# A change to a kernel

A Trainium2 kernel in Tile. Each change is traced through the code before it is run; then its result is given, and at the end why.

## The inputs

From the reference program:

~~~python
D_MODEL = 1024
BATCH = 1
SEQ = 256
DEPTH = 2
N_MIXERS = 4
GROUP_WIDTH = D_MODEL // N_MIXERS
HEAD_DIM = 64
N_GROUP_HEADS = GROUP_WIDTH // HEAD_DIM
D_FF = 4 * D_MODEL
N_MOD = 6
RMS_EPS = 1e-6
NEG_INF = -1e30
ROPE_THETA = 500000.0
ROPE_DIM = HEAD_DIM // 4
CONV_WIDTH = 3
CMP_BLOCK = 32
CMP_STRIDE = 16
CMP_HIDDEN = 2 * HEAD_DIM
SLC_BLOCK = 64
N_SLC = 16
N_INIT_BLOCKS = 1
N_LOCAL_BLOCKS = 2
FORCE_BONUS = 1e4
WINDOW = 512
Q_BLOCK = 128
N_BRANCH = 3
GLA_DK = HEAD_DIM // 2
GLA_DV = HEAD_DIM
GLA_RANK = 16
GLA_TAU = 16.0
GLA_CHUNK = 64
GMLP_CHUNK = 128
GMLP_DIM = GROUP_WIDTH // N_GROUP_HEADS
SPLIT_SIZES = (
    GROUP_WIDTH, GROUP_WIDTH, GROUP_WIDTH,
    GROUP_WIDTH, 2 * N_BRANCH * HEAD_DIM, N_BRANCH * N_GROUP_HEADS,
    N_GROUP_HEADS * GLA_DK, N_GROUP_HEADS * GLA_DK,
    N_GROUP_HEADS * GLA_DV, N_GROUP_HEADS * GLA_DV, GLA_RANK,
    GROUP_WIDTH, GROUP_WIDTH,
)
D_IN_PROJ = sum(SPLIT_SIZES)
N_EVEN = (DEPTH + 1) // 2
N_ODD = DEPTH // 2
def setup_inputs(seed=0):
    out = dict(first_inputs(seed))
    for name, value in second_inputs(seed + 1).items():
        if name != "x":
            out[name + "_2"] = value
    return out
def setup_inputs(seed=0):
    import zlib
    import numpy as np
    out = dict(_drawn_inputs(seed))
    spreads = {}
    factors = {'cmp_pos': 3.625,
     'gdn_a_log_2': 4.105,
     'gdn_dt_bias_2': 3.112,
     'gdn_norm_2': 6.528,
     'sb_q_norm_2': 8.0,
     'sb_k_norm_2': 8.0}
    for name, (base, spread) in spreads.items():
        noise = np.random.default_rng([zlib.crc32(name.encode()), seed]).standard_normal(out[name].shape)
        drawn = base * np.exp(spread * noise) if base else spread * noise
        out[name] = __import__('jax').numpy.asarray(drawn.astype(out[name].dtype))
    for name, factor in factors.items():
        out[name] = (out[name] * factor).astype(out[name].dtype)
    return out
~~~

## The kernel

This version passes the check below. Parts that the changes do not touch are left out, as marked.

~~~python
from contextlib import ExitStack
import numpy as np
import concourse.bass as bass
import concourse.tile as tile
from concourse import mybir
from concourse._compat import with_exitstack
F32 = mybir.dt.float32
F32R = mybir.dt.float32r
BF16 = mybir.dt.bfloat16
I32 = mybir.dt.int32
AF = mybir.ActivationFunctionType
ALU = mybir.AluOpType
AX = mybir.AxisListType
D = 1024
S = 256
KD = 8
EPS = 1e-6
NEG = -1e30
HYB_PER = 22
TWO_PI = 2.0 * np.pi
def _consts():
    p = np.arange(128)
    r, c = p[:, None], p[None, :]
    same = (r // 64) == (c // 64)
# ... lines 25 to 57 left out
    first = {k: np.ascontiguousarray(v, dtype=np.float32).reshape(128, -1) for k, v in out.items()}
    out = {}
    out["negtri"] = np.where(r >= c, -1.0, 0.0)
    out["strict"] = r < c
    for lv in range(6):
        b = 1 << lv
        m = (r // (2 * b) == c // (2 * b)) & (r // b % 2 == 0) & (c // b % 2 == 1)
        out[f"mt{lv}"] = m
        if lv == 0:
            out["m0"] = m.T
    out["mneg_st"] = np.where(r >= c, NEG, 0.0)
# ... lines 69 to 73 left out
    out["rsin"] = np.sin(ang.astype(np.float32))
    dt = t[None, :] - p[:, None]
    for h in range(4):
        lg = np.log1p(-(2.0 ** (-5.0 - h)))
        out[f"dec{h}"] = np.where(dt >= 0, np.exp(np.maximum(dt, 0) * lg), 0.0) / 16.0
    second = {k: np.ascontiguousarray(v, dtype=np.float32).reshape(128, -1) for k, v in out.items()}
    return first, second
def _lay(d):
    off, o = {}, 0
    for k, v in d.items():
        off[k] = (o, v.shape[1])
        o += v.shape[1]
    return off, o, np.concatenate(list(d.values()), axis=1)
_C1, _C2 = _consts()
_OFF1, _N1, _ARR1 = _lay(_C1)
_OFF2, _N2, _ARR2 = _lay(_C2)
LATER = 100
ORDER1 = (6, 7, 4, 5, 0, 1, 2, 3)
PACE = (0.0, 0.0, 0.0)
FILL = (2.5, 2.5, 2.5)
W_BUFS, MW_BUFS, HL_BUFS, U_BUFS, H_BUFS = 4, 4, 3, 35, 34
class Prog:
    def __init__(self, ctx, tc, t, stop=99):
        self.tc, self.nc, self.t, self.stop = tc, tc.nc, t, stop
        P = bass.MemoryType.PSUM
        self.cst = ctx.enter_context(tc.tile_pool(name="cst", bufs=1))
        self.wp = ctx.enter_context(tc.tile_pool(name="wp", bufs=W_BUFS))
        self.mwp = ctx.enter_context(tc.tile_pool(name="mwp", bufs=MW_BUFS))
        self.hlp = ctx.enter_context(tc.tile_pool(name="hlp", bufs=HL_BUFS))
        self.up = ctx.enter_context(tc.tile_pool(name="up", bufs=1))
        self.sp = ctx.enter_context(tc.tile_pool(name="sp", bufs=1))
        self.psA = ctx.enter_context(tc.tile_pool(name="psA", bufs=2, space=P))
        self.psM = ctx.enter_context(tc.tile_pool(name="psM", bufs=1, space=P))
        self.psX = ctx.enter_context(tc.tile_pool(name="psX", bufs=3, space=P))
        self.n = 0
        self.queue, self.pace, self.due = [], 0.0, 0.0
    def nm(self, s):
        self.n += 1
        return f"{s}{self.n}"
    def U(self, *shape, dt=F32, s="u"):
        if int(np.prod(shape)) <= 260:
            return self.up.tile([128, *shape], dt, name=self.nm(s), tag="h", bufs=H_BUFS)
        return self.up.tile([128, *shape], dt, name=self.nm(s), tag="u", bufs=U_BUFS)
    def C(self, *shape, dt=F32, s="c", p=128):
        return self.cst.tile([p, *shape], dt, name=self.nm(s))
    def V(self, *shape, dt=F32, s="v", bufs=8):
        return self.sp.tile([128, *shape], dt, name=self.nm(s), tag=f"v{int(np.prod(shape))}", bufs=bufs)
    def A(self, *shape):
        return self.psA.tile([128, *shape], F32, name=self.nm("pa"), tag="pa")
    def X(self, *shape):
        return self.psX.tile([128, *shape], F32, name=self.nm("px"), tag="px")
    def O(self, *shape):
        return self.psX.tile([128, *shape], F32, name=self.nm("po"), tag="po", bufs=2)
    def c1(self, k):
        o, n = _OFF1[k]
        return self.con1[:, o:o + n]
    def c2(self, k):
        return self.con2[k]
    def load2(self, *groups):
        self.con2 = {}
        for g in groups:
            o = _OFF2[g[0]][0]
            n = sum(_OFF2[k][1] for k in g)
            c = self.U(n, s="con")
            self.nc.gpsimd.dma_start(c, self.t["const2"][:, o:o + n])
            for k in g:
                self.con2[k] = c[:, _OFF2[k][0] - o:_OFF2[k][0] - o + _OFF2[k][1]]
    def act(self, out, in_, func, **kw):
        return self.nc.scalar.activation(out=out, in_=in_, func=func, **kw)
    def copy(self, out, in_):
        return self.nc.scalar.copy(out, in_)
    def tt(self, out, a, b, op, e=None):
        return (e or self.nc.vector).tensor_tensor(out=out, in0=a, in1=b, op=op)
    def mul(self, out, a, b):
        return self.tt(out, a, b, ALU.mult)
    def add(self, out, a, b):
        return self.tt(out, a, b, ALU.add)
    def sub(self, out, a, b):
        return self.tt(out, a, b, ALU.subtract)
    def ts(self, out, a, s1, op0, s2=None, op1=None, e=None):
        kw = {} if op1 is None else {"op1": op1}
        return (e or self.nc.vector).tensor_scalar(out=out, in0=a, scalar1=s1, scalar2=s2, op0=op0, **kw)
    def stt(self, out, a, s, b, op0, op1, e=None):
        return (e or self.nc.vector).scalar_tensor_tensor(out=out, in0=a, scalar=s, in1=b, op0=op0, op1=op1)
    def mm(self, out, lhsT, rhs, start=True, stop=True):
        return self.nc.tensor.matmul(out, lhsT=lhsT, rhs=rhs, start=start, stop=stop, skip_group_check=True)
    def tr(self, out, in_):
        return self.nc.tensor.transpose(out, in_, self.c1("ident"))
    def zero(self, t):
        self.nc.gpsimd.memset(t, 0.0)
        return t
    def bc(self, a, k):
        return a[:, None, :].to_broadcast([128, k, a.shape[-1]])
    def rsqrt(self, out, in_, scale, eps=None):
        self.act(out, in_, AF.Ln, scale=scale, bias=self.eps)
        self.act(out, out, AF.Exp, scale=-0.5)
    def sigmoid(self, out, in_):
        self.ts(out, in_, -40.0, ALU.max)
        self.act(out, out, AF.Exp, scale=-1.0)
        self.act(out, out, AF.Ln, bias=1.0)
        self.act(out, out, AF.Exp, scale=-1.0)
    def split(self, src, hi, lo):
        self.copy(hi, src)
        self.sub(lo, src, hi.bitcast(F32))
    def load(self, ap, n):
        w = self.wp.tile([128, 2048], F32, name=self.nm("w"), tag="w")
        ins = self.nc.sync.dma_start(w[:, :n], ap)
        self.due += self.pace
        self.last_load = ins
        while self.due >= 1.0:
            self.due -= 1.0
            self.mod_step()
        return w[:, :n]
    def mod_step(self):
        if self.queue:
            with self.tc.issue_after(getattr(self.last_load, "ins", self.last_load)), self.later(LATER):
                if next(self.queue[0], 0) == 0:
                    self.queue.pop(0)
    def load_split(self, ap, nk, n):
        w = self.load(ap, nk * n)
        parts = []
        hk = (nk + 1) // 2
        for a, b in ((0, hk), (hk, nk)):
            h = self.hlp.tile([128, 1024], F32R, name=self.nm("wh"), tag="wh")
            l = self.hlp.tile([128, 1024], F32R, name=self.nm("wl"), tag="wl")
            c = slice(0, (b - a) * n)
            self.split(w[:, a * n:b * n], h[:, c], l[:, c])
            parts += [(h[:, k * n:k * n + n], l[:, k * n:k * n + n]) for k in range(b - a)]
        return parts
    def mm3(self, out, wh, wl, xh, xl, first, last):
        self.mm(out, wh, xh, first, False)
        self.mm(out, wh, xl, False, False)
        self.mm(out, wl, xh, False, last)
    def chunk_a(self, ap, nk, nt, xs, order=None):
        w = self.load_split(ap, nk, nt * 128)
        ps = self.A(nt, S)
        order = order or range(nk)
        for i, k in enumerate(order):
            for n in range(nt):
                c = slice(n * 128, (n + 1) * 128)
                self.mm3(ps[:, n], w[k][0][:, c], w[k][1][:, c], *xs[k], i == 0 and n == 0, i == nk - 1 and n == nt - 1)
        return ps
    def deep_a(self, aps, nk, xs):
        ps = self.A(S)
        for i, ap in enumerate(aps):
            w = self.load_split(ap, nk, 128)
            for k in range(nk):
                self.mm3(ps, *w[k], *xs[i * nk + k], i + k == 0,
                         i == len(aps) - 1 and k == nk - 1)
        return ps
    def chunk_b(self, aps, nk, nc_, xs):
        ps = [self.A(nc_) for _ in range(2)]
        for i, ap in enumerate(aps):
# ... lines 227 to 236 left out
    def silu_c(self, ap):
        c = self.V(KD)
        self.nc.gpsimd.dma_start(c, ap)
        s = self.V(KD)
        self.sigmoid(s, c)
        self.mul(c, c, s)
        rep = self.C(KD, 32)
        self.copy(rep, c[:, :, None].to_broadcast([128, KD, 32]))
        return rep
    def mod(self, crep, wap, v, bias, out):
        ps = self.psM.tile([128, 512], F32, name=self.nm("pm"), tag="pm")
        for k in range(KD):
            w = self.mwp.tile([128, 1024], F32, name=self.nm("mw"), tag="mw")
# ... lines 250 to 253 left out
            if k < KD - 1:
                yield 1
        row = self.V(512, s="row", bufs=2)
        self.copy(row, ps)
        ab = self.V(2, KD, s="ab")
        for k in range(2):
# ... lines 260 to 263 left out
        self.add(ab[:, 0], ab[:, 0], ab[:, 1])
        self.add(out, ab[:, 0], bias)
    def sums(self, parts, src, **kw):
        q = self.U(S, s="sq")
        self.act(q, src, AF.Square, **kw)
        self.running(parts, q)
    def running(self, parts, q):
        if len(parts) == 2:
            self.add(parts[0], parts[0], parts[1])
            parts.pop()
        parts.append(q)
    def psum_of(self, accs):
        ps = self.X(S)
        for i, a in enumerate(accs):
            self.mm(ps, self.ones, a, i == 0, i == len(accs) - 1)
        return ps
    def rstd(self, accs, n):
        ps = self.psum_of(accs)
        r = self.U(S, s="rstd")
        self.rsqrt(r, ps, 1.0 / n)
        return r
    def norm_mod(self, r, scale, shift):
        hs = []
        for c in range(4):
            x = self.x[:, 2 * c:2 * c + 2]
            h = self.U(2, S, s="h")
            self.mul(h, x, self.bc(r, 2))
            for j in range(2):
                k = 2 * c + j
                self.act(h[:, j], h[:, j], AF.Identity, scale=scale[:, k:k + 1], bias=shift[:, k:k + 1])
            hi = self.U(2, S, dt=F32R, s="hh")
            lo = self.U(2, S, dt=F32R, s="hl")
            self.split(h, hi, lo)
            hs += [(hi[:, j], lo[:, j]) for j in range(2)]
        return hs
    def split_u(self, src):
        hi = self.U(2, S, dt=F32R, s="oh")
        lo = self.U(2, S, dt=F32R, s="ol")
        self.split(src, hi, lo)
        return [(hi[:, j], lo[:, j]) for j in range(2)]
    def start(self):
        nc, t = self.nc, self.t
        self.con1 = self.C(_N1, s="con1")
        nc.sync.dma_start(self.con1, t["const1"])
        self.x = self.C(KD, S, s="x")
        nc.sync.dma_start(self.x, t["x"])
        self.eps = self.C(1, s="eps")
        nc.vector.memset(self.eps, EPS)
        self.ones = self.C(128, s="ones")
        nc.vector.memset(self.ones, 1.0)
        self.identb = self.C(128, dt=BF16, s="identb")
        nc.vector.tensor_copy(self.identb, self.c1("ident"))
        self.mqk = self.C(128, dt=BF16, s="mqk")
        nc.vector.tensor_copy(self.mqk, self.c1("mneg_qk"))
    def rope_tables(self):
        nc = self.nc
        pi = self.U(S, dt=I32, s="pos")
        nc.gpsimd.dma_start(pi, self.t["pos"])
        pf = self.U(S, s="posf")
        nc.vector.tensor_copy(pf, pi)
        self.rc = self.C(2, S, s="rope")
        a = self.U(2, S, s="ang")
        self.ts(a[:, 1], pf, self.c1("invf"), ALU.mult)
        self.ts(a[:, 0], a[:, 1], float(np.pi / 2), ALU.add)
        k = self.U(2, S, s="angk")
        self.ts(k, a, float(1.0 / TWO_PI), ALU.mult)
        self.ts(k, k, 12582912.0, ALU.add)
        self.ts(k, k, -12582912.0, ALU.add)
        c1 = np.float32(6.28125)
        c2 = np.float32(TWO_PI - 6.28125)
        c2 = np.frombuffer((np.frombuffer(c2.tobytes(), np.uint32) & np.uint32(0xFFFFF000)).tobytes(), np.float32)[0]
        c3 = float(TWO_PI - float(c1) - float(c2))
        for cc in (float(c1), float(c2), c3):
            self.stt(a, k, -cc, a, ALU.mult, ALU.add)
        lim = 3.1415925
        self.ts(a, a, lim, ALU.min, -lim, ALU.max)
        self.act(self.rc, a, AF.Sin)
        self.rcos, self.rsin = self.rc[:, 0], self.rc[:, 1]
    def weave(self, fill, *gens):
        gens = list(gens)
        due = 0.0
        while gens:
            gens = [g for g in gens if next(g, 0) is None]
            due += fill
            while due >= 1.0:
                due -= 1.0
                self.mod_step()
    def vec(self, ap, n, tag):
        v = self.sp.tile([128, n], F32, name=self.nm("vec"), tag=tag, bufs=2)
        self.nc.gpsimd.dma_start(v, ap)
        return v
    def block1_vecs(self, l):
        t = self.t
        v = {}
        vec = self.vec(t["vec1"][l], 94, "vec1")
        o = 0
        for k, n in (("norm", 32), ("bmod", 48), ("conv", 6), ("gain", 8)):
            v[k] = vec[:, o:o + n]
            o += n
        return v
    def mods(self, blk, l, which, v):
        w = self.t[f"wmod{blk}"][l]
        if "m" not in v:
            v["done"] = set()
            v["m"] = self.sp.tile([128, 6, KD], F32, name=self.nm("mods"), tag="mods", bufs=2)
            v["s"] = self.sp.tile([128, 6, KD], F32, name=self.nm("modsc"), tag="modsc", bufs=2)
# ... lines 370 to 380 left out
    def mod_of(self, v, i, kind="m"):
        while i not in v["done"]:
            if next(self.queue[0], 0) == 0:
                self.queue.pop(0)
        return v[kind][:, i]
    def drain(self):
        while self.queue:
            for _ in self.queue.pop(0):
                pass
    def zeros1(self):
        z = {}
        for k, sh in (("kz0", (2, S)), ("kz1", (2, S)), ("z0", (16, 32)), ("z1", (16, 32)), ("Kbd", (2, 128)),
                      ("Vbd", (256,)), ("pc", (2, 128)), ("lrT", (S,)), ("w2b", (128,)),
                      ("qz0", (4, 128)), ("qz1", (4, 128)), ("kdz", (4, 128)), ("qiz", (4, 128))):
            z[k] = self.zero(self.U(*sh, s=k))
        self.nc.gpsimd.memset(z["lrT"][:17], 1.0)
        return z
    def mixer1(self, l, v, hs, z):
        R = {}
        self.mix_out = [None] * 8
        self.weave(FILL[l], self.proj1(l, hs, R), self.nsa(l, R, z, v), self.gla(l, R, z, v), self.gmlp(l, R, v),
                   self.conv3(R, v))
# ... lines 403 to 421 left out
        ps = self.chunk_a(wi[6], 8, 2, hs)
# ... lines 423 to 445 left out
    def group(self, m, o, v):
        acc = self.U(2, S)
        self.act(acc, o, AF.Square)
        r = self.rstd([acc[:, 0], acc[:, 1]], 256)
        for j in range(2):
            self.stt(o[:, j], o[:, j], v["gain"][:, 2 * m + j:2 * m + j + 1], r, ALU.mult, ALU.mult)
        self.mix_out[2 * m:2 * m + 2] = self.split_u(o)
    def nsa(self, l, R, z, v):
        nc, t = self.nc, self.t
        while "tm" not in R:
            yield
        q, kw, tm = R["q"], R["kw"], R["tm"]
        gates = [tm[tt][0][:, 0:12] for tt in range(2)]
        vsw = [[tm[tt][0][:, 28 + 64 * b:92 + 64 * b] for b in range(2)] for tt in range(2)]
        kr = kw[:, 0]
        pr = self.X(2, S)
        self.mm(pr, self.c1("rot"), q)
        pk = self.X(S)
        self.mm(pk, self.c1("rot"), kr)
        qr = self.U(2, S, s="qr")
        t1 = self.U(2, S)
        self.mul(t1, pr, self.bc(self.rsin, 2))
        self.mul(qr, q, self.bc(self.rcos, 2))
        self.add(qr, qr, t1)
        t2 = self.U(2, S)
        self.mul(t2[:, 0], pk, self.rsin)
# ... lines 472 to 475 left out
        self.mm(psw, self.c1("swap"), krr)
        self.copy(z["kz0"][0:64, 0], krr[0:64])
        nc.vector.tensor_copy(z["kz1"][64:128, 1], krr[64:128])
        self.copy(z["kz0"][64:128, 1], psw[64:128])
        nc.vector.tensor_copy(z["kz1"][0:64, 0], psw[0:64])
        yield
        g = self.V(2, 12, s="gate")
        for tt in range(2):
            self.ts(g[:, tt], gates[tt], -40.0, ALU.max)
        self.act(g, g, AF.Exp, scale=-1.0)
        self.ts(g, g, 1.0, ALU.add)
        nc.vector.reciprocal(out=g, in_=g)
        g3 = g.rearrange("p t (h b) -> p t h b", b=3)
        po = self.O(2, S)
        n = 0
        comp = self.nsa_cmp(l, q, kw, z, g3, R)
        next(comp)
        yield
        for tt in range(2):
            nk = tt + 1
            for p in range(2):
                for b in range(2):
                    ps = self.X(2, nk * 128)
                    self.mm(ps, qr[:, p, tt * 128:(tt + 1) * 128], z[f"kz{b}"][:, :, 0:nk * 128], True, False)
                    self.mm(ps[:, :, tt * 128:nk * 128], self.identb, self.bc(self.mqk, 2), False, True)
                    m = self.V(2, s="m2", bufs=16)
                    nc.vector.tensor_reduce(out=m, in_=ps, axis=AX.X, op=ALU.max)
                    self.ts(m, m, -0.125, ALU.mult)
                    pe = self.U(2, nk * 128)
                    sm = self.V(2, s="s2", bufs=16)
                    for h in range(2):
                        self.act(pe[:, h], ps[:, h], AF.Exp, scale=0.125, bias=m[:, h:h + 1], accum_out=sm[:, h:h + 1])
                    nc.vector.reciprocal(out=sm, in_=sm)
                    self.mul(sm, sm, g3[:, tt, 2 * p:2 * p + 2, 1 + b])
                    for h in range(2):
                        self.ts(pe[:, h], pe[:, h], sm[:, h:h + 1], ALU.mult)
                    pt = self.X(nk, 2, 128)
                    for st in range(nk):
                        for h in range(2):
                            self.tr(pt[:, st, h], pe[:, h, st * 128:(st + 1) * 128])
                    pts = self.U(nk, 2, 128)
                    if b:
                        self.copy(pts, pt)
                    else:
                        nc.vector.tensor_copy(pts, pt)
                    for st in range(nk):
                        for h in range(2):
                            self.mm(po[64 * h:64 * h + 64, p, tt * 128:(tt + 1) * 128], vsw[st][b],
                                    pts[:, st, h], n == 0 and st == 0, False)
                    n += 1
                    next(comp, 0)
                    yield
        for _ in comp:
            yield
        for p in range(2):
            for tt in range(2):
                self.mm(po[:, p, tt * 128:(tt + 1) * 128], z["Vbd"][:, 128 * p:128 * p + 128], R["pcT"][:, tt],
                        False, p == 1 and tt == 1)
        o = self.U(2, S, s="nsa")
        self.copy(o, po)
        self.group(1, o, v)
    def nsa_cmp(self, l, q, kw, z, g3, R):
        nc, t = self.nc, self.t
        w1 = [self.load(t["cw1"][l, j], 2048).rearrange("p (a n) -> p a n", a=16) for j in range(2)]
        cw = self.sp.tile([128, 224], F32, name=self.nm("cw"), tag="cw", bufs=1)
# ... lines 541 to 543 left out
        for j in range(2):
            pos = cw[:, 192 + 16 * j:208 + 16 * j]
            for par in range(2):
                rows = slice(64 * par, 64 * par + 64)
                src = kw[:, 1] if par == j else psc
                win = bass.AP(tensor=src.tensor, offset=src[rows].offset + par,
                              ap=[list(src[rows].ap[0]), [2, 16], [16, 15]])
                self.add(z[f"z{j}"][rows, :, 0:15], win, pos[rows, :, None].to_broadcast([64, 16, 15]))
        yield
        pre = self.X(128)
# ... lines 554 to 559 left out
        pres = self.U(128)
        self.copy(pres, pre)
        ph = self.X(256)
        self.mm(ph, pres, self.c1("sel"))
# ... lines 564 to 580 left out
        for tt in range(2):
# ... lines 582 to 586 left out
        for tt in range(2):
# ... lines 588 to 594 left out
        sm = self.V(8, s="sm")
        nc.vector.tensor_reduce(out=sm, in_=ce, axis=AX.X, op=ALU.add)
        nc.vector.reciprocal(out=sm, in_=sm)
        self.mul(sm.rearrange("p (t h) -> p t h", t=2), sm.rearrange("p (t h) -> p t h", t=2), g3[:, :, :, 0])
        for tt in range(2):
# ... lines 600 to 604 left out
        for tt in range(2):
# ... lines 606 to 608 left out
    def gla(self, l, R, z, gv):
# ... lines 610 to 616 left out
        lv = [self.U(256, s="lv") for _ in range(2)]
        for tt in range(2):
# ... lines 619 to 621 left out
        for tt in range(2):
            self.tr(pl[0:16, tt * 128:(tt + 1) * 128], lr[tt])
        self.copy(z["lrT"][0:16, :], pl[0:16, :])
        px = self.X(2, 128)
        for tt in range(2):
# ... lines 627 to 629 left out
        self.act(a, a, AF.Exp, scale=-1.0)
        self.act(a, a, AF.Ln, bias=1.0)
        la = self.U(2, 128)
        self.stt(la, px, 0.0, a, ALU.min, ALU.subtract)
        yield
        pb = self.X(S)
        for tt in range(2):
            self.mm(pb[:, tt * 128:(tt + 1) * 128], la[:, tt], self.c1("tri16"))
        b = self.U(4, 64, s="b")
        self.copy(b.rearrange("p n t -> p (n t)"), pb)
        d1 = self.U(4, 64)
        d4 = self.U(4, 64)
        self.sub(d1, b, b[:, :, 32:33].to_broadcast([128, 4, 64]))
        self.sub(d4, b[:, :, 63:64].to_broadcast([128, 4, 64]), b)
        e1, e2, e3 = self.U(4, 64), self.U(4, 64), self.U(4, 64)
        self.act(e2, d1, AF.Exp, scale=-1.0)
        self.act(e1, d1, AF.Exp)
        self.act(e3, b, AF.Exp)
        self.act(d4, d4, AF.Exp)
        sc = 32.0 ** -0.5
        yield
        while "lqk" not in R:
            yield
        lqk = R["lqk"]
# ... lines 654 to 657 left out
        for tt in range(2):
            for h in range(4):
                rows = slice(32 * h, 32 * h + 32)
                cols = slice(tt * 128, tt * 128 + 128)
                self.stt(z[f"qz{tt}"][rows, h], qf[rows, cols], sc, f(e1)[rows, cols], ALU.mult, ALU.mult)
        for n in range(4):
            cols = slice(n * 64, n * 64 + 64)
            o = (n % 2) * 64
            self.stt(z["qiz"][:, n, o:o + 64], qf[:, cols], sc, e3[:, n], ALU.mult, ALU.mult)
        yield
        kd = self.U(S)
        self.mul(kd, kf, f(d4))
        pkd = self.X(2, 128)
        for tt in range(2):
            self.tr(pkd[:, tt], kd[:, tt * 128:(tt + 1) * 128])
        for n in range(3):
            rows = slice((n % 2) * 64, (n % 2) * 64 + 64)
            self.copy(z["kdz"][rows, n], pkd[rows, n // 2])
        po = self.O(2, S)
        state = None
        first = True
        sts = []
        for n in range(3):
            pkv = self.X(256)
            self.mm(pkv, z["kdz"][:, n], lv[n // 2])
            s = self.U(256, s="st")
            self.mul(s, pkv, self.c1("bd"))
            if state is not None:
                self.stt(s, state, e3[:, n, 63:64], s, ALU.mult, ALU.add)
            state = s
            sts.append(s)
            yield
        for tt in range(2):
            pa = self.X(4, 128)
            self.mm(pa, ke[:, tt * 128:(tt + 1) * 128], z[f"qz{tt}"])
            at = self.U(4, 128, s="at")
            self.mul(at, pa, self.bc(self.c1("tri"), 4))
            for h in range(4):
                p, o = h // 2, 64 * (h % 2)
                self.mm(po[o:o + 64, p, tt * 128:(tt + 1) * 128], lv[tt][:, 64 * h:64 * h + 64], at[:, h],
                        tt == 0 and h < 2, False)
            yield
        for n in range(1, 4):
            for p in range(2):
                self.mm(po[:, p, (n // 2) * 128:(n // 2) * 128 + 128], sts[n - 1][:, 128 * p:128 * p + 128],
                        z["qiz"][:, n], False, n == 3 and p == 1)
        sq = self.U(2, S)
        self.act(sq, po, AF.Square)
        pn = self.X(2, S)
        self.mm(pn, self.c1("blk64"), sq)
        r = self.U(2, S)
        self.rsqrt(r, pn, 1.0 / 64)
        while "lg" not in R:
            yield
        lg = R["lg"]
        sg = self.U(2, S)
        self.sigmoid(sg, lg)
        self.mul(lg, lg, sg)
        self.mul(r, r, po)
        self.mul(r, r, lg)
        self.group(2, r, gv)
    def gmlp(self, l, R, v):
        nc, t = self.nc, self.t
        while "lg" not in R:
            yield
        tm = R["tm"]
        ws = self.U(4, 128, s="ws")
        nc.gpsimd.dma_start(ws, t["ws"][l])
        wb = self.U(2, 128, s="wb")
        nc.gpsimd.dma_start(wb, t["gb"][l])
        self.mul(ws, ws, self.bc(self.c1("triu"), 4))
        pm = self.O(2, S)
        for tt in range(2):
            yield
            mv = tm[tt][1][:, 78:334].rearrange("p (g c) -> p g c", g=4)
            s1 = self.V(4, s="ln1")
            nc.vector.tensor_reduce(out=s1, in_=mv, axis=AX.X, op=ALU.add)
            self.ts(s1, s1, 1.0 / 64, ALU.mult)
            vn = self.U(4, 64, s="vn")
            self.sub(vn, mv, s1[:, :, None].to_broadcast([128, 4, 64]))
            sq = self.U(4, 64)
            self.act(sq, vn, AF.Square)
            s2 = self.V(4, s="ln2")
            nc.vector.tensor_reduce(out=s2, in_=sq, axis=AX.X, op=ALU.add)
            self.rsqrt(s2, s2, 1.0 / 64)
            self.mul(vn, vn, s2[:, :, None].to_broadcast([128, 4, 64]))
            for g in range(4):
                o = 64 * (g % 2)
                self.mm(pm[o:o + 64, g // 2, tt * 128:(tt + 1) * 128], vn[:, g], ws[:, g],
                        tt == 0 and g < 2, tt == 1 and g > 1)
        o = self.U(2, S, s="gm")
        pv = pm.rearrange("p a (n t) -> p a n t", n=2)
        ov = o.rearrange("p a (n t) -> p a n t", n=2)
        self.add(ov, pv, wb[:, :, None, :].to_broadcast([128, 2, 2, 128]))
        while "mu" not in R:
            yield
        self.mul(o, o, R["mu"])
        self.group(3, o, v)
    def layer1(self, l, sx, r):
        t = self.t
        v = self.v1[l]
        hs = self.norm_mod(r, self.mod_of(v, 1, "s"), self.mod_of(v, 0))
        z = self.zeros1()
        self.mixer1(l, v, hs, z)
        sx, r = self.post1(self.tiles2(t["wo1"][l], self.mix_out, ORDER1), self.mod_of(v, 2, "s"), sx)
        hs = self.norm_mod(r, self.mod_of(v, 4, "s"), self.mod_of(v, 3))
        hid = []
        for c in range(16):
            ps = self.chunk_a(t["wup1"][l, c], 8, 2, hs)
            r = self.U(2, S, s="relu")
            self.act(r, ps, AF.Relu)
            self.mul(r, r, r)
            hid += self.split_u(r)
        return self.post1(self.tiles1(t["wdn1"][l], 2, 16, hid), self.mod_of(v, 5, "s"), sx)
    def post1(self, tiles, b, sx):
        ts_, yy, xt, t2 = [None] * KD, [], [], []
        for j, y in tiles:
            t = self.U(S, s="t")
            self.act(t, y, AF.Copy, scale=b[:, j:j + 1])
            ts_[j] = t
            self.sums(yy, y)
# ... lines 779 to 784 left out
        px = self.psum_of(xt)
        u = self.U(S, s="u")
        self.mul(u, r, p2)
        self.stt(u, px, 2.0, u, ALU.mult, ALU.add)
        self.mul(u, u, r)
        new = self.U(S, s="sx")
# ... lines 791 to 810 left out
    def silu_mul(self, out, x, y):
        self.sigmoid(out, x)
        self.mul(out, out, x)
        if y is not None:
            self.mul(out, out, y)
    def conv4(self, ps, w):
# ... lines 817 to 828 left out
        return s
    def unit(self, y, scale):
        sq = self.U(2, S)
        self.act(sq, y, AF.Square)
        ps = self.X(2, S)
        self.mm(ps, self.ones, sq)
        self.rsqrt(sq, ps, 1.0)
        if scale == 1.0:
            self.mul(y, y, sq)
        else:
            self.stt(y, y, scale, sq, ALU.mult, ALU.mult)
        return y
    def hybrid(self, v, hs, out):
        nc = self.nc
        self.load2(("negtri", "strict"), ("mt0", "m0", "mt1", "mt2"), ("mt3", "mt4", "mt5"), ("mneg_st", "mneg_dec"))
        self.mst = self.U(128, dt=BF16, s="mst")
        nc.vector.tensor_copy(self.mst, self.c2("mneg_st"))
        self.mdec = self.U(128, dt=BF16, s="mdec")
        nc.vector.tensor_copy(self.mdec, self.c2("mneg_dec"))
        self.negones = self.U(128, s="negones")
        nc.vector.memset(self.negones, -1.0)
        R = {}
        self.weave(FILL[2], self.proj2(v, hs, R), self.gdn(v, R, out), self.stick(v, R, out))
# ... lines 852 to 883 left out
        self.nc.vector.reciprocal(out=q, in_=q)
# ... lines 885 to 894 left out
    def gdn_gates(self, v, gab):
# ... lines 896 to 898 left out
        for tt in range(2):
            self.add(x[:, tt], gab[tt][0], v["dtb"])
            self.ts(beta[:, tt], gab[tt][1], -40.0, ALU.max)
        self.act(beta, beta, AF.Exp, scale=-1.0)
        self.ts(beta, beta, 1.0, ALU.add)
        nc.vector.reciprocal(out=beta, in_=beta)
        l = self.V(2, 4, s="gl")
        self.act(l, x, AF.Abs)
        self.act(l, l, AF.Exp, scale=-1.0)
# ... lines 908 to 912 left out
        for tt in range(2):
# ... lines 914 to 918 left out
        G = self.V(2, 4, s="G")
# ... lines 920 to 928 left out
    def gdn(self, v, R, out):
# ... lines 930 to 937 left out
        st = {}
        for hp in range(2):
# ... lines 940 to 943 left out
            for tt in range(2):
# ... lines 945 to 962 left out
                L = self.U(2, 128, s="L")
                self.mul(L, pk[:, 0], b2(gt["beta"][:, tt, hh]))
                self.mul(L, L, pd)
                AT = self.U(2, 128, s="AT")
# ... lines 967 to 970 left out
                T = self.U(2, 128, s="T")
                X = self.U(2, 128, s="X")
# ... lines 973 to 981 left out
        for lv in range(1, 6):
            for g in st.values():
# ... lines 984 to 986 left out
                Q = self.U(2, 128, s="Q")
# ... lines 988 to 991 left out
                X = self.U(2, 128, s="X")
                if lv < 5:
                    for h in range(2):
                        self.mm(p3[:, 1, h], Q[:, h], g["T"][:, h], False, h == 1)
                    T = self.U(2, 128, s="T")
# ... lines 997 to 1015 left out
        for tt in range(2):
# ... lines 1017 to 1062 left out
            yield
    def gdn_side(self, gt, R, st):
        b2 = lambda a: a[:, :, None].to_broadcast([128, 2, 128])
        for hp in range(2):
            kn, vv = R["k", hp], R["v", hp]
            hh = slice(2 * hp, 2 * hp + 2)
            for tt in range(2):
                c = slice(tt * 128, tt * 128 + 128)
                g = st[hp, tt]
                pt = self.X(2, 2, 128)
                for h in range(2):
                    self.tr(pt[:, 0, h], kn[:, h, c])
                    self.tr(pt[:, 1, h], vv[:, h, c])
                g["Rw"] = self.U(2, 128, s="Rw")
                self.mul(g["Rw"], pt[:, 0], b2(gt["cw"][:, tt, hh]))
                g["Rv"] = self.U(2, 128, s="Rv")
                self.mul(g["Rv"], pt[:, 1], b2(gt["beta"][:, tt, hh]))
                g["kd"] = self.U(2, 128, s="kd")
                self.mul(g["kd"], pt[:, 0], b2(gt["es"][:, tt, hh]))
    def stick(self, v, R, out):
        nc = self.nc
        gq = self.V(1, s="gq8")
        self.ts(gq, v["gq"], 0.125, ALU.mult)
        for c in range(2):
            while ("sk", c) not in R:
                yield
            qz, ks = [], []
            for kind in ("sq", "sk"):
# ... lines 1091 to 1095 left out
                self.rsqrt(sq, ps, 1.0 / 64)
                if kind == "sq":
                    for j in range(2):
                        z = self.zero(self.U(2, S, s="sqz"))
                        for h in range(2):
                            r = slice(64 * h, 64 * h + 64)
                            self.stt(z[r, h], s[r, j], gq[r], sq[r, j], ALU.mult, ALU.mult)
                        qz.append(z)
                else:
                    self.stt(s, s, v["gk"], sq, ALU.mult, ALU.mult)
                    ks = [s[:, 0], s[:, 1]]
            yield
            po = self.O(2, S)
            for j in range(2):
                for h in range(2):
                    hd = 4 * c + 2 * j + h
                    val = [R["sv"][tt][hd // 4][:, 4 + 64 * (hd % 4):68 + 64 * (hd % 4)] for tt in range(2)]
                    z = self.A(384)
                    zd = z.rearrange("p (a n) -> p a n", n=128)[:, 0:3:2]
                    self.mm(z[:, 0:256], ks[j][:, 0:128], qz[j][:, h], True, False)
                    self.mm(z[:, 256:384], ks[j][:, 128:256], qz[j][:, h, 128:256], False, False)
                    e = self.U(384)
                    ed = e.rearrange("p (a n) -> p a n", n=128)[:, 0:3:2]
                    self.ts(e, z, 40.0, ALU.min)
                    self.act(e, e, AF.Exp)
                    self.act(e, e, AF.Ln, bias=1.0)
                    self.tt(e, e, z, ALU.max)
                    self.mul(ed, ed, self.bc(self.c2("strict"), 2))
                    self.mm(z, self.c2("negtri"), e, False, False)
                    self.mm(z[:, 128:256], self.negones, e[:, 256:384], False, False)
                    self.mm(zd, self.identb, self.bc(self.mst, 2), False, True)
                    a = self.U(384)
                    self.act(a, z, AF.Exp)
                    r = slice(64 * h, 64 * h + 64)
                    self.mm(po[r, j], val[0], a[:, 0:256], j == 0, False)
                    self.mm(po[r, j, 128:256], val[1], a[:, 256:384], False, j == 1)
                    yield
            out[4 + 2 * c:6 + 2 * c] = self.split_u(po)
    def retention(self, v, hs, out):
        nc, t = self.nc, self.t
        self.load2(("rcos", "rsin"), ("dec0", "dec1"), ("dec2", "dec3"))
        for h in range(4):
            w = t["rwin"][h]
            qk = []
            for i in range(2):
                ps = self.chunk_a(w[i], 8, 2, hs)
                t1 = self.U(2, S)
                self.mul(t1, ps, self.bc(self.c2("rcos"), 2))
                t2 = self.U(2, S)
                self.mul(t2, ps, self.bc(self.c2("rsin"), 2))
                r = self.U(2, S, s="rqk")
                self.sub(r[:, 0], t1[:, 0], t2[:, 1])
                self.add(r[:, 1], t1[:, 1], t2[:, 0])
                qk.append(r)
            q, k = qk
            vt = [self.U(512, s="rv") for _ in range(2)]
            for i in range(2):
                ps = self.chunk_b([w[2 + i]], 8, 256, hs)
                for tt in range(2):
                    self.copy(vt[tt][:, 256 * i:256 * i + 256], ps[tt])
            s = self.X(384)
            for j in range(2):
                self.mm(s[:, 0:256], k[:, j, 0:128], q[:, j], j == 0, j == 1)
            for j in range(2):
                self.mm(s[:, 256:384], k[:, j, 128:256], q[:, j, 128:256], j == 0, j == 1)
            sT = self.U(384, s="rs")
            dec = self.c2(f"dec{h}")
            self.mul(sT[:, 0:256], s[:, 0:256], dec)
            self.mul(sT[:, 256:384], s[:, 256:384], dec[:, 0:128])
            po = [self.X(2, S) for _ in range(2)]
            for e in range(4):
                c = slice(128 * e, 128 * e + 128)
                self.mm(po[e // 2][:, e % 2], vt[0][:, c], sT[:, 0:256], e % 2 == 0, False)
                self.mm(po[e // 2][:, e % 2, 128:256], vt[1][:, c], sT[:, 256:384], False, e % 2 == 1)
            sq = [self.U(2, S) for _ in range(2)]
            for i in range(2):
                self.act(sq[i], po[i], AF.Square)
            self.add(sq[0], sq[0], sq[1])
            r = self.rstd([sq[0][:, 0], sq[0][:, 1]], 512)
            for i in range(2):
                o = self.U(2, S)
                self.mul(o, po[i], self.bc(r, 2))
                g = self.U(2, S)
                self.silu_mul(g, self.chunk_a(w[4 + i], 8, 2, hs), o)
                out += self.split_u(g)
    def post2(self, tiles, gt):
        sq = []
        for j, y in tiles:
            self.stt(self.x[:, j], y, gt[:, j:j + 1], self.x[:, j], ALU.mult, ALU.add)
            self.sums(sq, self.x[:, j])
        return self.rstd(sq, D)
    def tiles2(self, w, xs, order):
        for c in range(4):
            ps = self.chunk_a(w[c], 8, 2, xs, order)
            for n in range(2):
                yield 2 * c + n, ps[:, n]
    def tiles1(self, w, nl, nk, xs):
        for j in range(KD):
            yield j, self.deep_a([w[j, i] for i in range(nl)], nk, xs)
    def layer2(self, l, r):
        t = self.t
        v = self.v2[l]
        hs = self.norm_mod(r, self.mod_of(v, 1, "s"), self.mod_of(v, 0))
        os_ = [None] * 8 if l == 0 else []
        if l == 0:
            self.hybrid(v, hs, os_)
            r = self.post2(self.tiles2(t["hwo"], os_, (4, 5, 6, 7, 0, 1, 2, 3)), self.mod_of(v, 2))
        else:
            self.retention(v, hs, os_)
            r = self.post2(self.tiles1(t["rwo"][:, None], 1, 16, os_), self.mod_of(v, 2))
        hs = self.norm_mod(r, self.mod_of(v, 4, "s"), self.mod_of(v, 3))
# ... lines 1207 to 1214 left out
    def later(self, n):
        return self.tc.high_priority(offset=-n)
# ... lines 1217 to 1228 left out
        for _ in self.mods(1, 0, (1, 0), self.v1[0]):
# ... lines 1230 to 1259 left out
@with_exitstack
def stacked_kernel(ctx: ExitStack, tc: tile.TileContext, t, stop=99):
    Prog(ctx, tc, t, stop).run()
def _rows(w):
    return w.reshape(128, 8, -1)
def _dcols(w):
    return w.reshape(*w.shape[:-1], 128, 8).swapaxes(-1, -2).reshape(w.shape)
def _chunks(w3, n):
    p, k, N = w3.shape
    return w3.reshape(p, k, N // n, n).transpose(2, 0, 1, 3).reshape(N // n, p, k * n)
# ... lines 1270 to 1340 left out
def kernel(**inputs):
# ... lines 1342 to 1345 left out
    t = {k[3:]: nc.dram_tensor(k, v.shape, mybir.dt.from_np(v.dtype), kind="ExternalInput").ap()
         for k, v in arrays.items()}
    t["out"] = nc.dram_tensor("out_0_dram", (128, 8, 256), F32, kind="ExternalOutput").ap()
# ... lines 1349 to 1354 left out
~~~

## The check

Each version is built for the chip and then run in the instruction-level simulator with its race detector on. The run must end, and the outputs must be finite and agree with the reference within bounds. A version can fail by a data race, a semaphore race, a deadlock, NaN or inf, wrong values, a read of memory that it has not written, or a refusal by the build. The simulator fills memory that was never written with NaN and refuses most reads of bytes that still belong to an earlier tile. Tile gives a tile its slot at its first write; tiles of one tag take their slots in the order in which the code first writes them, while other ready work may be reordered; a deadlock over slots is found when the kernel is built. The race detector takes semaphore waits and drains, with what follows from them, as order. Queue order serves between TensorE's matmuls and transposes, except in the row-tile case below; on another engine it does not order a compute instruction's write after an earlier compute instruction's read, whatever the distance. It also counts as data races, when nothing orders them, two engines on one PSUM bank and 32-partition quadrant, reads included; two matmuls from different row tiles of one tiling mode into one bank and quadrant; and two Pool instructions in which different Q7 cores both read or both write the same 16 partitions, the cores being counted from each operand's start partition. A wait on an engine's compute instruction covers its earlier compute instructions. Most reads of SBUF or PSUM bytes last written under another tensor's name are refused, padding included.

## Change 1, to the kernel above

~~~diff
--- before.py
+++ after.py
@@ -104,7 +104,7 @@
         self.sp = ctx.enter_context(tc.tile_pool(name="sp", bufs=1))
         self.psA = ctx.enter_context(tc.tile_pool(name="psA", bufs=2, space=P))
         self.psM = ctx.enter_context(tc.tile_pool(name="psM", bufs=1, space=P))
-        self.psX = ctx.enter_context(tc.tile_pool(name="psX", bufs=3, space=P))
+        self.psX = ctx.enter_context(tc.tile_pool(name="psX", bufs=2, space=P))
         self.n = 0
         self.queue, self.pace, self.due = [], 0.0, 0.0
     def nm(self, s):
@@ -122,8 +122,10 @@
         return self.psA.tile([128, *shape], F32, name=self.nm("pa"), tag="pa")
     def X(self, *shape):
         return self.psX.tile([128, *shape], F32, name=self.nm("px"), tag="px")
+    def Y(self, *shape):
+        return self.psX.tile([128, *shape], F32, name=self.nm("py"), tag="py")
     def O(self, *shape):
-        return self.psX.tile([128, *shape], F32, name=self.nm("po"), tag="po", bufs=2)
+        return self.psX.tile([128, *shape], F32, name=self.nm("po"), tag="po", bufs=1)
     def c1(self, k):
         o, n = _OFF1[k]
         return self.con1[:, o:o + n]
@@ -285,16 +287,15 @@
     def norm_mod(self, r, scale, shift):
         hs = []
         for c in range(4):
-            x = self.x[:, 2 * c:2 * c + 2]
             h = self.U(2, S, s="h")
-            self.mul(h, x, self.bc(r, 2))
+            hi = self.U(2, S, dt=F32R, s="hh")
+            lo = self.U(2, S, dt=F32R, s="hl")
             for j in range(2):
                 k = 2 * c + j
-                self.act(h[:, j], h[:, j], AF.Identity, scale=scale[:, k:k + 1], bias=shift[:, k:k + 1])
-            hi = self.U(2, S, dt=F32R, s="hh")
-            lo = self.U(2, S, dt=F32R, s="hl")
-            self.split(h, hi, lo)
-            hs += [(hi[:, j], lo[:, j]) for j in range(2)]
+                self.stt(h[:, j], self.x[:, k], scale[:, k:k + 1], r, ALU.mult, ALU.mult)
+                self.act(hi[:, j], h[:, j], AF.Identity, bias=shift[:, k:k + 1])
+                self.stt(lo[:, j], h[:, j], shift[:, k:k + 1], hi[:, j].bitcast(F32), ALU.add, ALU.subtract)
+                hs.append((hi[:, j], lo[:, j]))
         return hs
     def split_u(self, src):
         hi = self.U(2, S, dt=F32R, s="oh")
@@ -491,40 +492,41 @@
         comp = self.nsa_cmp(l, q, kw, z, g3, R)
         next(comp)
         yield
-        for tt in range(2):
-            nk = tt + 1
-            for p in range(2):
-                for b in range(2):
-                    ps = self.X(2, nk * 128)
-                    self.mm(ps, qr[:, p, tt * 128:(tt + 1) * 128], z[f"kz{b}"][:, :, 0:nk * 128], True, False)
-                    self.mm(ps[:, :, tt * 128:nk * 128], self.identb, self.bc(self.mqk, 2), False, True)
-                    m = self.V(2, s="m2", bufs=16)
-                    nc.vector.tensor_reduce(out=m, in_=ps, axis=AX.X, op=ALU.max)
-                    self.ts(m, m, -0.125, ALU.mult)
-                    pe = self.U(2, nk * 128)
-                    sm = self.V(2, s="s2", bufs=16)
-                    for h in range(2):
-                        self.act(pe[:, h], ps[:, h], AF.Exp, scale=0.125, bias=m[:, h:h + 1], accum_out=sm[:, h:h + 1])
-                    nc.vector.reciprocal(out=sm, in_=sm)
-                    self.mul(sm, sm, g3[:, tt, 2 * p:2 * p + 2, 1 + b])
-                    for h in range(2):
-                        self.ts(pe[:, h], pe[:, h], sm[:, h:h + 1], ALU.mult)
-                    pt = self.X(nk, 2, 128)
-                    for st in range(nk):
-                        for h in range(2):
-                            self.tr(pt[:, st, h], pe[:, h, st * 128:(st + 1) * 128])
-                    pts = self.U(nk, 2, 128)
-                    if b:
-                        self.copy(pts, pt)
-                    else:
-                        nc.vector.tensor_copy(pts, pt)
-                    for st in range(nk):
-                        for h in range(2):
-                            self.mm(po[64 * h:64 * h + 64, p, tt * 128:(tt + 1) * 128], vsw[st][b],
-                                    pts[:, st, h], n == 0 and st == 0, False)
-                    n += 1
-                    next(comp, 0)
-                    yield
+        for tt, ps_, b in ((0, (0, 1), 0), (0, (0, 1), 1), (1, (0,), 0), (1, (0,), 1), (1, (1,), 0), (1, (1,), 1)):
+            nk, nh = tt + 1, 2 * len(ps_)
+            rows = slice(tt * 128, tt * 128 + 128)
+            ps = self.Y(nh, nk * 128)
+            for i, p in enumerate(ps_):
+                self.mm(ps[:, 2 * i:2 * i + 2], qr[:, p, rows], z[f"kz{b}"][:, :, 0:nk * 128], i == 0, False)
+            self.mm(ps[:, :, tt * 128:nk * 128], self.identb, self.bc(self.mqk, nh), False, True)
+            m = self.V(nh, s="m2", bufs=8)
+            nc.vector.tensor_reduce(out=m, in_=ps, axis=AX.X, op=ALU.max)
+            self.ts(m, m, -0.125, ALU.mult)
+            pe = self.U(nh, nk * 128)
+            sm = self.V(nh, s="s2", bufs=8)
+            for h in range(nh):
+                self.act(pe[:, h], ps[:, h], AF.Exp, scale=0.125, bias=m[:, h:h + 1], accum_out=sm[:, h:h + 1])
+            nc.vector.reciprocal(out=sm, in_=sm)
+            h0 = 2 * ps_[0]
+            self.mul(sm, sm, g3[:, tt, h0:h0 + nh, 1 + b])
+            self.mul(pe, pe, sm[:, :, None].to_broadcast([128, nh, nk * 128]))
+            pt = ps.rearrange("p h (k n) -> p h k n", k=nk)
+            for h in range(nh):
+                for st in range(nk):
+                    self.tr(pt[:, h, st], pe[:, h, st * 128:(st + 1) * 128])
+            pts = self.U(nh, nk, 128)
+            if b:
+                self.copy(pts, pt)
+            else:
+                nc.vector.tensor_copy(pts, pt)
+            for h in range(nh):
+                for st in range(nk):
+                    hd = h0 + h
+                    self.mm(po[64 * (hd % 2):64 * (hd % 2) + 64, hd // 2, rows], vsw[st][b], pts[:, h, st],
+                            n == 0 and h < 2 and st == 0, False)
+            n += 1
+            next(comp, 0)
+            yield
         for _ in comp:
             yield
         for p in range(2):
@@ -673,9 +675,7 @@
         for n in range(3):
             rows = slice((n % 2) * 64, (n % 2) * 64 + 64)
             self.copy(z["kdz"][rows, n], pkd[rows, n // 2])
-        po = self.O(2, S)
         state = None
-        first = True
         sts = []
         for n in range(3):
             pkv = self.X(256)
@@ -687,16 +687,20 @@
             state = s
             sts.append(s)
             yield
+        ats = []
         for tt in range(2):
             pa = self.X(4, 128)
             self.mm(pa, ke[:, tt * 128:(tt + 1) * 128], z[f"qz{tt}"])
             at = self.U(4, 128, s="at")
             self.mul(at, pa, self.bc(self.c1("tri"), 4))
+            ats.append(at)
+            yield
+        po = self.X(2, S)
+        for tt in range(2):
             for h in range(4):
                 p, o = h // 2, 64 * (h % 2)
-                self.mm(po[o:o + 64, p, tt * 128:(tt + 1) * 128], lv[tt][:, 64 * h:64 * h + 64], at[:, h],
+                self.mm(po[o:o + 64, p, tt * 128:(tt + 1) * 128], lv[tt][:, 64 * h:64 * h + 64], ats[tt][:, h],
                         tt == 0 and h < 2, False)
-            yield
         for n in range(1, 4):
             for p in range(2):
                 self.mm(po[:, p, (n // 2) * 128:(n // 2) * 128 + 128], sts[n - 1][:, 128 * p:128 * p + 128],
@@ -726,7 +730,7 @@
         wb = self.U(2, 128, s="wb")
         nc.gpsimd.dma_start(wb, t["gb"][l])
         self.mul(ws, ws, self.bc(self.c1("triu"), 4))
-        pm = self.O(2, S)
+        vns = []
         for tt in range(2):
             yield
             mv = tm[tt][1][:, 78:334].rearrange("p (g c) -> p g c", g=4)
@@ -741,16 +745,19 @@
             nc.vector.tensor_reduce(out=s2, in_=sq, axis=AX.X, op=ALU.add)
             self.rsqrt(s2, s2, 1.0 / 64)
             self.mul(vn, vn, s2[:, :, None].to_broadcast([128, 4, 64]))
+            vns.append(vn)
+        while "mu" not in R:
+            yield
+        pm = self.X(2, S)
+        for tt in range(2):
             for g in range(4):
                 o = 64 * (g % 2)
-                self.mm(pm[o:o + 64, g // 2, tt * 128:(tt + 1) * 128], vn[:, g], ws[:, g],
+                self.mm(pm[o:o + 64, g // 2, tt * 128:(tt + 1) * 128], vns[tt][:, g], ws[:, g],
                         tt == 0 and g < 2, tt == 1 and g > 1)
         o = self.U(2, S, s="gm")
         pv = pm.rearrange("p a (n t) -> p a n t", n=2)
         ov = o.rearrange("p a (n t) -> p a n t", n=2)
         self.add(ov, pv, wb[:, :, None, :].to_broadcast([128, 2, 2, 128]))
-        while "mu" not in R:
-            yield
         self.mul(o, o, R["mu"])
         self.group(3, o, v)
     def layer1(self, l, sx, r):
@@ -1105,8 +1112,10 @@
                     self.stt(s, s, v["gk"], sq, ALU.mult, ALU.mult)
                     ks = [s[:, 0], s[:, 1]]
             yield
-            po = self.O(2, S)
+            hi = self.U(2, S, dt=F32R, s="oh")
+            lo = self.U(2, S, dt=F32R, s="ol")
             for j in range(2):
+                as_, vals = [], []
                 for h in range(2):
                     hd = 4 * c + 2 * j + h
                     val = [R["sv"][tt][hd // 4][:, 4 + 64 * (hd % 4):68 + 64 * (hd % 4)] for tt in range(2)]
@@ -1126,11 +1135,16 @@
                     self.mm(zd, self.identb, self.bc(self.mst, 2), False, True)
                     a = self.U(384)
                     self.act(a, z, AF.Exp)
+                    as_.append(a)
+                    vals.append(val)
+                    yield
+                po = self.Y(S)
+                for h in range(2):
                     r = slice(64 * h, 64 * h + 64)
-                    self.mm(po[r, j], val[0], a[:, 0:256], j == 0, False)
-                    self.mm(po[r, j, 128:256], val[1], a[:, 256:384], False, j == 1)
-                    yield
-            out[4 + 2 * c:6 + 2 * c] = self.split_u(po)
+                    self.mm(po[r], vals[h][0], as_[h][:, 0:256], True, False)
+                    self.mm(po[r, 128:256], vals[h][1], as_[h][:, 256:384], False, True)
+                self.split(po, hi[:, j], lo[:, j])
+                out[4 + 2 * c + j] = (hi[:, j], lo[:, j])
     def retention(self, v, hs, out):
         nc, t = self.nc, self.t
         self.load2(("rcos", "rsin"), ("dec0", "dec1"), ("dec2", "dec3"))
~~~

### Trace

1. Hunks in diff order.
   - The `psX` pool goes from `bufs=3` to `bufs=2`, so tag `px` has two slots.
   - A new helper `Y` makes tag `py` with the pool's two slots. `O` (tag `po`) goes from two slots to one.
   - `norm_mod`: the scale and `r` are applied in one `stt`. `hi` comes straight from the activation, and `lo` from a second `stt`. Tiles `h`, `hi`, `lo` stay in tag `u`.
   - `nsa`: eight trips become six. Scores sit in a `py` tile that the transposes reuse. `m2`/`s2` move to tags `v4`/`v2` with eight slots.
   - `gla`: `po` moves from tag `po` to `px`, and its matmuls come after both `at` tiles.
   - `gmlp`: `pm` moves from tag `po` to `px`, allocated after the wait for `mu`.
   - `stick`: the `po` tile of both pairs becomes one `py` tile per `j`, split per `j` into `hi`/`lo`.
   - `retention` appears only as trailing context; its body is unaltered.

2. PSUM total. Before: `pa` 2, `pm` 1, `px` 3, `po` 2, which is 8 banks. After: `pa` 2, `pm` 1, `px` 2, `py` 2, `po` 1, which is again 8. The Trainium skill's PSUM page gives 8 banks of 2 KiB per partition. `Y(4, 128)` and `Y(2, 256)` are each 512 fp32, exactly one bank. The space fits.

3. `norm_mod`. For c=0, j=0: `h = x[:,0] * scale * r`, `hi = F32R(h + shift)`, `lo = (h + shift) - hi`. Before, `h` was scaled and shifted first, then split. The result is the same up to rounding. Each `stt` has two SBUF tensors of 128 partitions and one [128,1] scalar, all starting at partition 0. `hi[:, j].bitcast(F32)` is written by the activation just before it is read. The first-write order stays `h`, `hi`, `lo`. Nothing breaks here.

4. `nsa` scores. Trip 0 is (tt=0, p=(0,1), b=0): nk=1, nh=4. The matmul for p=0 has start True and writes columns 0..255. For p=1 start is False; are its columns 256..511 stale? A starting matmul clears the bits of the whole bank on the quadrants written, so the second matmul overwrites. The mask matmul then adds onto all 512 columns. Middle trip (1,(0,),1): nh=2, one matmul of 2x256 with start True, and the mask on columns 128..255 of each head. The last trip is the same with p=1.

5. `nsa` transposes into `ps`. Does a transpose overwrite scores still being read? `self.tr(pt[:, h, st], pe...)` reads `pe`, which the DVE `mul(pe, pe, ...)` finished after every `Exp` and after `tensor_reduce`. Tile orders the PE write behind those readers. In trip 0 the four blocks cover 4x128 columns. No transposed block is accumulated onto, so bit clearing does no harm.

6. `nsa` output. At n=0, st=0, heads h=0 and h=1 start, on partitions 0..63 and 64..127, clearing both halves. Heads 2 and 3 write column block 1 with start False onto clear bits. tt=1 writes columns 128..255, also clear. The final `Vbd` matmuls accumulate. `sm` has nh columns against `g3[:, tt, h0:h0+nh, 1+b]`, which has shape [128, nh]. The small tiles rotate through eight slots, each pair read within its own trip. `pts[:, h, st]` matches the order in which `pt` was filled. `po` has one user in the printed mixer-1 code, so one slot serves there. The skipped lines of `nsa_cmp` cannot be checked.

7. `gla` with two `px` slots. `po = self.X(2, S)` is live until `self.mul(r, r, po)`, and `r` needs `pn = self.X(2, S)`. That is two live at once, allocated back to back without a yield between. The next `px` of another generator can use `pn`'s slot once `rsqrt` has read it. Two slots are enough for this pair. If `lg` were late, `po` would be held longer; the `proj1` lines that set it are left out.

8. `gmlp`. `pm` is read by `self.add(ov, pv, ...)` at once, before `group` asks for its own `px`. One slot is held. Both `vn` tiles wait in tag `u`. `R["mu"]` is present before `pm` is written.

9. `stick`. `po = self.Y(S)` per j: h=0 starts on partitions 0..63 and h=1 on 64..127, so each clears its own quadrants. `po[r, 128:256]` then accumulates with start False. `split` reads all 128 partitions, both halves written. `out[4+2c+j]` fills 4..7 one by one, the same entries as before. The slot is released after `split`.

10. Remaining `px` users after the cut from three to two. Which printed code holds several `px` tiles whose last reads depend on another `px` tile?
    - `unit` and `group` each hold one. `post1` shows `px` and `p2`, two in the printed part.
    - `gdn` is mostly left out.
    - `retention` needs a full count.

11. `retention`, head h=0, in order:
    - `s = self.X(384)`: released after the two `mul` into `sT`.
    - `po = [self.X(2, S) for _ in range(2)]`: first written by the e=0 and e=2 matmuls. Two `px` tiles are live.
    - `self.act(sq[i], po[i], AF.Square)` reads both, but this is not their last read.
    - `r = self.rstd([sq[0][:, 0], sq[0][:, 1]], 512)` calls `psum_of`, which does `ps = self.X(S)`: a third `px` tile, first written by a matmul with `self.ones`.
    - `self.mul(o, po[i], self.bc(r, 2))` is the last read of each `po[i]`, and it reads `r`.

12. Can the third tile get a slot? Before the change the slots held `po[0]`, `po[1]` and `ps`: three of three. Now there are two, and both hold `po[0]` and `po[1]`. `ps` needs one released. The release of `po[0]` waits for `mul(o, po[0], r)`; `r` waits for `rsqrt(r, ps, ...)`, which waits for the matmul into `ps`. The same holds for `po[1]`. The cycle is closed by data dependence, so no reordering of ready work breaks it.

13. Could `ps` come from another tag? `X` fixes `tag="px"`, and the extra slots went to `py`, which only `nsa` and `stick` use in the printed code. `po[0]` and `po[1]` cannot share one bank either, since each `X(2, S)` fills a bank. Is the code reached? `layer2` calls `self.retention(v, hs, os_)` for l other than 0, and with DEPTH = 2 there is an l = 1. `run` is left out, but that branch supplies the second layer's mixer.

14. Weighing. Arithmetic, PSUM flags and bank count in the edited blocks hold up. The certain fault lies in the unedited `retention`, where three mutually dependent `px` tiles must fit in two slots on every schedule. Tile finds slot deadlocks while building, before any simulated data, so this comes ahead of any possible value fault. The forecast is a deadlock at build.

Verdict before the run: it deadlocks (chance of passing: 4 in 100).

### Result

The version deadlocked.

~~~text
DeadlockException: Deadlock detected!
Tile px2230_13330 (needed by I-13331, InstMatmult from kernel.py::161) is waiting for a slot of tag 'px' of pool 'psX' (bufs=2); all of that tag's slots are held by px2226_13315, px2227_13316.
Tile pa2257_13490 (needed by I-13491, InstMatmult from kernel.py::161) is waiting for a slot of tag 'pa' of pool 'psA' (bufs=2); all of that tag's slots are held by pa2239_13349, pa2249_13421.
Tile w2306_13842 (needed by I-13843, InstDMACopy from kernel.py::182) is waiting for a slot of tag 'w' of pool 'wp' (bufs=4); all of that tag's slots are held by w2261_13546, w2274_13616, w2281_13678, w2296_13770.
Tile wh2264_13552 (needed by I-13554, InstTensorCopy from kernel.py::146) is waiting for a slot of tag 'wh' of pool 'hlp' (bufs=3); all of that tag's slots are held by wh2253_13482, wh2255_13486, wh2262_13548.
If the tiles on a line above must be live at the same time, raise bufs= for their tag or give some of them another tag.
  line 1363, in kernel: with tile.TileContext(nc, schedule_with_timeline_sim=True) as tc:
~~~

## Trying a fix

Step 12 found it: `px2226` and `px2227` are the two `po` tiles of `retention`, filling `bufs=2`, and `px2230` is the `ps` of `psum_of`. The `pa`, `w` and `wh` lines are likely queued behind it. Tag `py` offers two other slots without an added bank.

~~~diff
--- before.py
+++ after.py
@@ -1177,5 +1177,5 @@
             self.mul(sT[:, 0:256], s[:, 0:256], dec)
             self.mul(sT[:, 256:384], s[:, 256:384], dec[:, 0:128])
-            po = [self.X(2, S) for _ in range(2)]
+            po = [self.Y(2, S) for _ in range(2)]
             for e in range(4):
                 c = slice(128 * e, 128 * e + 128)
~~~

Both `po` tiles take the two `py` slots, so `s` and the sum tile of `psum_of` find `px` slots free, and each head's last `mul` frees `py` for the next. The total stays 8 banks. The printed `py` users, `nsa` and `stick`, come earlier and let go of their tiles. The left-out lines of `gdn` and `nsa_cmp`, or a race or wrong value hidden behind the build failure, remain the risk. Chance of passing: 85 in 100.

The patched version passed the check.

The run confirms that the build now orders the kernel and that the outputs pass; the patched version was not run on a chip. The patch cures the fault, since `po` no longer competes with the sum tile of `psum_of`. It gives up no part of the change and adds no bank; a head's `po` pair waits for the previous pair's last reads. Copying both `po` tiles to `U` tiles before `rstd` is another possible place, not tested.

## Why change 1 failed

Tiles that must be live together cannot outnumber their tag's slots, because a slot is freed only by the last use of the tile that holds it. The rule rests on the code's data dependences and on the kind of error that the build reports. Before the change, the third `px` slot took the sum tile, so `retention` could finish its reads of `po`.

On a chip. The build stops while the instructions are being ordered, so no program exists and nothing reaches a chip.

The trace in hindsight. Steps 11 to 13 decided it, and they hold: a count of live tiles, a cycle closed by data, and no other tag to draw from as the code stood.

Steps 6, 7, 10 and 13 rested partly on left-out lines (`nsa_cmp`, `proj1`, `gdn`, `post1`, `run`). The patched version keeps the changed `norm_mod`, `nsa`, `gla`, `gmlp` and `stick` blocks, so its pass settles the doubts about those under this check. The trace named no second fault, and the run showed none. Step 8 is wrong on one point without bearing on the forecast: each `vn` is `U(4, 64)`, 256 elements, and `U` gives up to 260 elements the tag `h`, so both `vn` tiles wait in tag `h` and not in `u`.

To carry over. When a change lowers `bufs` of a shared tag, count in every user of that tag, unedited functions and helpers such as `rstd` included, the tiles whose last reads depend on a further tile of the same tag, together with that further tile.
